# A change to a kernel

A Trainium2 kernel in raw Bass. Each change is traced through the code before it is run; then its result is given, and at the end why.

## The inputs

From the reference program:

~~~python
D_MODEL = 1024
BATCH = 1
SEQ = 256
DEPTH = 2
GRID_W = 64
NA_HEADS = 8
NA_HEAD_DIM = 64
NA_WIN_R = 8
NA_WIN_C = 16
NA_W = NA_HEADS * NA_HEAD_DIM
MLA_HEADS = 4
MLA_Q_RANK = 384
MLA_KV_RANK = 256
MLA_NOPE = 128
MLA_ROPE = 64
MLA_V = 128
MLA_QK = MLA_NOPE + MLA_ROPE
MLA_W = MLA_HEADS * MLA_V
GQA_HEADS = 8
GQA_KV_HEADS = 2
GQA_HEAD_DIM = 64
GQA_WINDOW = 128
GQA_Q_W = GQA_HEADS * GQA_HEAD_DIM
GQA_KV_W = GQA_KV_HEADS * GQA_HEAD_DIM
BLOCK = 128
N_BRANCH = 3
D_FF = 2816
CONV_W = 3
ROPE_THETA = 10000.0
EPS = 1e-6
NEG_INF = -1e30
IN_SPLITS = (3 * NA_W, MLA_Q_RANK, MLA_KV_RANK, MLA_ROPE, GQA_Q_W, 2 * GQA_KV_W, N_BRANCH * D_MODEL)
IN_W = 3 * NA_W + MLA_Q_RANK + MLA_KV_RANK + MLA_ROPE + GQA_Q_W + 2 * GQA_KV_W + N_BRANCH * D_MODEL
DEEPNORM_ALPHA = (2 * DEPTH) ** 0.25
DEEPNORM_BETA = (8 * DEPTH) ** -0.25
LN_EPS = 1e-5
ROPE_THETA_2 = 500000.0
ROPE_FRACTION = 4
RWKV_HEAD_DIM = 64
RWKV_DIM = D_MODEL // 2
RWKV_HEADS = RWKV_DIM // RWKV_HEAD_DIM
def setup_inputs(seed=0):
    out = dict(first_inputs(seed))
    for name, value in second_inputs(seed + 1).items():
        if name != "x":
            out[name + "_2"] = value
    return out
def setup_inputs(seed=0):
    import zlib
    import numpy as np
    out = dict(_drawn_inputs(seed))
    spreads = {}
    factors = {'b_gate': 8.0,
     'na_rpb': 3.345,
     'mla_qa_g': 8.0,
     'mla_kva_g': 6.646,
     'gqa_sink': 8.0,
     'ab_w_up_2': 8.0,
     'ab_a0_2': 8.0,
     'ab_k_k_2': 59.435,
     'ab_k_a_2': 23.604,
     'ab_lnx_g_2': 28.43,
     'ab_lnx_b_2': 26.437}
    for name, (base, spread) in spreads.items():
        noise = np.random.default_rng([zlib.crc32(name.encode()), seed]).standard_normal(out[name].shape)
        drawn = base * np.exp(spread * noise) if base else spread * noise
        out[name] = __import__('jax').numpy.asarray(drawn.astype(out[name].dtype))
    for name, factor in factors.items():
        out[name] = (out[name] * factor).astype(out[name].dtype)
    return out
~~~

## The kernel

This version passes the check below. Parts that the changes do not touch are left out, as marked.

~~~python
from contextlib import ExitStack
import numpy as np
import concourse.bass as bass
from concourse import mybir
F32 = mybir.dt.float32
F32R = mybir.dt.float32r
ALU = mybir.AluOpType
ACT = mybir.ActivationFunctionType
AX = mybir.AxisListType
P = 128
T = 256
D = 1024
# ... lines 13 to 19 left out
HALF = 512
# ... lines 21 to 72 left out
    at, cols, n = {}, [], 0
    for name in names:
        at[name] = (n, c[name].shape[1])
        cols.append(c[name])
        n += c[name].shape[1]
    return at, np.ascontiguousarray(np.concatenate(cols, axis=1).astype(np.float32))
# ... lines 79 to 96 left out
    at, n = {}, 0
    for key, name, _ in param_list():
        w = -(-PARAM_LEN[name] // P)
        at[key] = n
# ... lines 101 to 112 left out
    def up(self, name, *what, by=1):
        self.count[name] = self.count.get(name, 0) + by
        assert what not in self.named, what
        self.named[what] = (name, self.count[name])
        return self.sem(name)
    def same(self, what, as_):
        self.named[what] = self.named[as_]
    def at(self, *what):
        if self.table is None:
            return None, 0
        name, n = self.table[what]
        return self.sem(name), n
# ... lines 125 to 131 left out
    def wait_ge(self, sem, n):
        if n > 0 and n > self.done.get(sem.name, 0):
            self.done[sem.name] = n
            self.e.wait_ge(sem, n)
# ... lines 136 to 138 left out
        self.rings, self.at, self.of, self.back = {}, {}, {}, [0] * 8
        self.taken, self.takes = [0] * 8, 0
    def assign(self, **rings):
        self.rings, self.at = {k: sorted(r, key=lambda b: self.taken[b]) for k, r in rings.items()}, {k: 0 for k in rings}
    def take(self, w, key, ring="lin", readers=1):
# ... lines 144 to 160 left out
    def __init__(self, key, name, layer, rows, tiles, x, per_unit=None, kpart=None, xk=None, together=False, readers=1):
        self.key, self.name, self.layer, self.rows, self.tiles, self.x = key, name, layer, list(rows), tiles, x
# ... lines 163 to 168 left out
    def __init__(self, hi, lo, key, by_tokens=False):
        self.hi, self.lo, self.key, self.by_tokens = hi, lo, key, by_tokens
    def name(self, part, k, tb=1):
# ... lines 172 to 174 left out
HALVES = [np.arange(0, HALF), np.arange(HALF, D)]
def program(nc, dram, places, before):
# ... lines 177 to 179 left out
    up, at = sig.up, sig.at
# ... lines 181 to 192 left out
    X = sb(top, "X", [P, 2, D])
# ... lines 194 to 198 left out
    tst = sb(top, "tst", [P, 2, 20])
    diag = sb(top, "diag", [P, 2, P])
    spare = sb(top, "spare", [P, HALF])
# ... lines 202 to 210 left out
    def par_col(key, j=0):
# ... lines 212 to 228 left out
    def split_hi(e, w, u):
# ... lines 230 to 233 left out
        e.activation(whi[u % NHI][:, 0:n], raw[u % NRAW][:, 0:n], ACT.Copy).then_inc(up("w_hi", "whi", u))
# ... lines 235 to 258 left out
        if job.key not in unit_of:
# ... lines 260 to 278 left out
        ins = e.matmul(out, wl, x.hi[:, kk, :], start=False, stop=last)
# ... lines 280 to 329 left out
    def row_pe(e, w, job, j, pi, tb, q0=0, q1=None, ring="lin"):
        u, ks, _, _ = begin(job, j)[pi]
        x, key, n = job.x, (job.key, j, tb), len(job.tiles[j])
# ... lines 333 to 366 left out
        for tb in range(2):
# ... lines 368 to 370 left out
    def row_act(e, w, job, j, tb, dst):
        w.wait_ge(*at("full", (job.key, j, tb)))
        e.activation(dst, banks.tile((job.key, j, tb))[:, 0:len(job.tiles[j])], ACT.Copy).then_inc(banks.free((job.key, j, tb)))
# ... lines 374 to 404 left out
        for tb in range(2):
            ins = e.matmul(bank[:, tb * P:tb * P + P], nst[:, c + tb:c + tb + 1].broadcast_to([P, P]), ident, start=True, stop=True)
        ins.then_inc(banks.full(key))
    def root_act(e, w, n):
        i = w.next("norm")
        w.wait_ge(*at("stats", i))
        e.activation(nst[:, 0:2], banks.tiles[STAT][:, 2:4], ACT.Sqrt, bias=eps_rms, scale=1.0 / (n * P)).then_inc(up("root", "root", i))
        sig.same(("stat_read", i), ("root", i))
    def root_dve(e, w):
        i = w.next("norm")
        w.wait_ge(*at("root", i))
        e.reciprocal(nst[:, 2:4], nst[:, 0:2]).then_inc(up("rinv", "rinv", i))
    def rms_pe(e, w):
        i = w.next("norm")
        spread_pe(e, w, 2, ("spread", i), at("rinv", i))
    def rms_dve(e, w, src, n, gkey, lo, hi, key, keep=None):
# ... lines 421 to 441 left out
    def rms_act(e, w, n, hi, key, keep=None):
        for k in range(n):
            d = scr[k % NSCR][:, :] if keep is None else keep[:, k, :]
            w.wait_ge(*at(key, "d", k))
            e.activation(hi[:, k, :], d, ACT.Copy).then_inc(up("h_hi", key, "hi", k))
    def rms_pool(e, w, n, lo, hi, key, keep=None):
# ... lines 448 to 451 left out
    def x_half(j, tb):
        return X[:, tb, HALF * j:HALF * j + HALF]
    def res_dve(e, w, job, j, tb, scale, need=None):
# ... lines 455 to 457 left out
        x, out = x_half(j, tb), banks.tile((job.key, j, tb))[:, :]
        if scale == 1.0:
            e.tensor_tensor(x, x, out, ALU.add).then_inc(banks.free((job.key, j, tb)))
        else:
            e.scalar_tensor_tensor(x, x, scale, out, ALU.mult, ALU.add).then_inc(banks.free((job.key, j, tb)))
    def rms_sum_act(e, w, key, j, tb, need):
        s = tst[:, tb, :]
# ... lines 465 to 468 left out
        e.activation(spare[:, :], x_half(j, tb), ACT.Square, accum_out=s[:, j:j + 1]).then_inc(up("sums", "spare", n))
        w.wait_ge(*at("spare", n))
        if j == 0:
            e.activation(s[:, 2:3], s[:, 0:1], ACT.Identity, bias=eps_rms, scale=1.0 / D).then_inc(up("sums", key, "sum0", tb))
        else:
            w.wait_ge(*at(key, "sum0", tb))
            e.activation(s[:, 3:4], s[:, 1:2], ACT.Sqrt, bias=s[:, 2:3], scale=1.0 / D).then_inc(up("x_root", key, "root", tb))
    def rms_diag_dve(e, w, key, tb):
        s = tst[:, tb, :]
        w.wait_ge(*at(key, "root", tb))
        e.reciprocal(s[:, 4:5], s[:, 3:4]).then_inc(up("x_rinv", key, "rinv", tb))
        w.wait_ge(*at(key, "rinv", tb))
        e.tensor_scalar(diag[:, tb, :], ident, s[:, 4:5], None, ALU.mult).then_inc(up("diag", key, "diag", tb))
    def ln_stats_dve(e, w, key, j, tb, need):
        w.wait_ge(*at(*need))
        e.bn_stats(tst[:, tb, 6 + 6 * j:12 + 6 * j], x_half(j, tb)).then_inc(up("bn", key, "bn", j, tb))
        if j == 1:
            w.wait_ge(*at(key, "bn", 0, tb))
            w.wait_ge(*at(key, "bn", 1, tb))
            e.bn_aggr(tst[:, tb, 0:2], tst[:, tb, 6:18]).then_inc(up("bn", key, "mean", tb))
    def ln_root_act(e, w, key, tb):
        s = tst[:, tb, :]
        w.wait_ge(*at(key, "mean", tb))
        e.activation(s[:, 3:4], s[:, 1:2], ACT.Sqrt, bias=eps_ln).then_inc(up("x_root", key, "root", tb))
    def ln_scale_dve(e, w, key, tb):
        s = tst[:, tb, :]
        w.wait_ge(*at(key, "root", tb))
        e.reciprocal(s[:, 4:5], s[:, 3:4]).then_inc(up("x_rinv", key, "rinv", tb))
        w.wait_ge(*at(key, "rinv", tb))
        e.scalar_tensor_tensor(s[:, 5:6], s[:, 0:1], -1.0, s[:, 4:5], ALU.mult, ALU.mult).then_inc(up("x_rinv", key, "offset", tb))
        e.tensor_scalar(x_half(0, tb), x_half(0, tb), s[:, 0:1], s[:, 4:5], ALU.subtract, ALU.mult).then_inc(up("x_n", key, "xn", 0, tb))
    def ln_scale_act(e, w, key, tb):
        s = tst[:, tb, :]
        w.wait_ge(*at(key, "offset", tb))
        e.activation(x_half(1, tb), x_half(1, tb), ACT.Identity, bias=s[:, 5:6], scale=s[:, 4:5]).then_inc(up("x_n_act", key, "xn", 1, tb))
    def turn_x_pe(e, w, key, kind, tb):
        for q in range(4):
            bank = banks.take(w, ("xt", key, tb, q))
            for g in range(2):
                f = 2 * q + g
                out, x = bank[:, g * P:g * P + P], X[:, tb, f * P:f * P + P]
# ... lines 510 to 515 left out
            ins.then_inc(banks.full(("xt", key, tb, q)))
# ... lines 517 to 520 left out
    def h_act(e, w, key, tb):
        for q in range(4):
            w.wait_ge(*at(key, "d", q, tb))
            e.activation(pair(Hh, q, tb), h_scr(q), ACT.Copy).then_inc(up("h_hi", key, "hi", 2 * q, tb))
            sig.same((key, "hi", 2 * q + 1, tb), (key, "hi", 2 * q, tb))
    def h_dve(e, w, key, gkey, bkey, tb):
        for n in range(5):
            if n < 4:
                bank = banks.tile(("xt", key, tb, n))
                if tb:
                    w.wait_ge(*at(key, "lo", 2 * n, 0))
                w.wait_ge(*at("full", ("xt", key, tb, n)))
                for g in range(2):
                    f, out, x = 2 * n + g, scr[n][:, g * P:g * P + P], bank[:, g * P:g * P + P]
                    if bkey is None:
                        ins = e.tensor_scalar(out, x, par_col(gkey, f), None, ALU.mult)
                    else:
                        ins = e.tensor_scalar(out, x, par_col(gkey, f), par_col(bkey, f), ALU.mult, ALU.add)
                ins.then_inc(banks.free(("xt", key, tb, n)))
                sig.same((key, "d", n, tb), ("free", ("xt", key, tb, n)))
            if n:
                q = n - 1
                w.wait_ge(*at(key, "hi", 2 * q, tb))
                e.tensor_tensor(pair(Hl, q, tb), h_scr(q), pair(Hh, q, tb).bitcast(F32), ALU.subtract).then_inc(up("h_lo", key, "lo", 2 * q, tb))
                sig.same((key, "lo", 2 * q + 1, tb), (key, "lo", 2 * q, tb))
    def gains_act(e, w, n):
        if n:
            w.wait_ge(*at("x_ready", n - 1, 1))
        k = 2 if n else 1
        e.dma_start(gains[:, 0:k, :], dram["gains"][:, n, 0:k, :]).then_inc(up("ld_g", "gains", n, by=16), 16)
    def gains_pool(e, w, key, n, tb, plus):
        x = X[:, tb, :]
        w.wait_ge(*at("gains", n))
        w.wait_ge(*at("full", ("xt", key, tb, 3)))
        if plus:
# ... lines 556 to 567 stand in the diff
        w.wait_ge(*at(key, "mean", tb))
        for j in range(2):
            e.scalar_tensor_tensor(x_half(j, tb), x_half(j, tb), s[:, 0:1], gains[:, 0, HALF * j:HALF * j + HALF], ALU.subtract, ALU.mult).then_inc(up("x_n", key, "xn", j, tb))
        w.wait_ge(*at(key, "root", tb))
        e.reciprocal(s[:, 4:5], s[:, 3:4]).then_inc(up("x_rinv", key, "rinv", tb))
        w.wait_ge(*at(key, "rinv", tb))
        for j in range(2):
            w.wait_ge(*at(key, "xn", j, tb))
            e.scalar_tensor_tensor(x_half(j, tb), x_half(j, tb), s[:, 4:5], gains[:, 1, HALF * j:HALF * j + HALF], ALU.mult, ALU.add).then_inc(up("result", "result", j, tb))
    def end_pe(e, w, job, key, kind):
        blocks = row_blocks(job)
        for b in blocks[:-1]:
            row_pe(e, w, job, *b)
        if kind != "last":
            turn_x_pe(e, w, key, kind, 0)
        row_pe(e, w, job, *blocks[-1])
    def end_act(e, w, job, key, kind):
        last = last_unit(job)
        for n, (j, tb) in enumerate(row_done(job)):
            ahead_to(e, w, split_hi, begun[(job.key, 0)][-1] + AHEAD_HI if n < 2 and len(begun[(job.key, 0)]) > 1 else last + AHEAD_HI if n == 3 else last - 1 + AHEAD_HI)
            if n == (2 if len(begun[(job.key, 0)]) > 1 else 0):
                e.activation(nst[:, 12:13], eps_rms, ACT.Sqrt)
# ... lines 590 to 597 left out
    def end_dve(e, w, job, key, kind, gkey, bkey, scale, need=None):
        last = last_unit(job)
        for n, (j, tb) in enumerate(row_done(job)):
            ahead_to(e, w, split_lo, begun[(job.key, 0)][-1] + AHEAD_LO if n < 2 and len(begun[(job.key, 0)]) > 1 else last + AHEAD_LO if n == 3 else last - 1 + AHEAD_LO)
            res_dve(e, w, job, j, tb, scale, need)
# ... lines 603 to 614 left out
        def __init__(self, key, ctx, cos, sin, perm, table, tmp=None):
# ... lines 616 to 632 left out
    def rot_act(e, w, job, j, tn):
# ... lines 634 to 638 left out
        e.activation(tn.raw[n % 2][:, :], banks.tile((job.key, j))[:, 0:T], ACT.Copy).then_inc(banks.free((job.key, j)))
# ... lines 640 to 645 left out
    def turn_dve(e, w, job, j, tn, place):
# ... lines 647 to 651 left out
        dst, scale = place(j)
        w.wait_ge(*at("full", ("perm", job.key, j)))
        e.scalar_tensor_tensor(tmp, banks.tile(("perm", job.key, j))[:, 0:T], scale, tn.sin, ALU.mult, ALU.mult).then_inc(banks.free(("perm", job.key, j)))
        e.scalar_tensor_tensor(z, z, scale, tn.cos, ALU.mult, ALU.mult).then_inc(up("rot_cos", "cos", tn.key, n))
        w.wait_ge(*at("free", ("perm", job.key, j)))
        w.wait_ge(*at("cos", tn.key, n))
        e.tensor_tensor(dst, z, tmp, ALU.add).then_inc(up("rot", "turned", tn.key, n))
        sig.same(("rotated", job.key, j), ("turned", tn.key, n))
    class Attn:
        def __init__(self, key, heads, s_ring, t_ring, small, pairs=None):
            self.key, self.heads, self.s_ring, self.t_ring, self.small, self.pairs = key, heads, s_ring, t_ring, small, pairs
            self.n, self.ng = len(heads), len(heads[0]["qk"])
        def buf(self, i, g):
            return self.s_ring[(i * self.ng + g) % len(self.s_ring)]
    def head(**kw):
        return dict(dict(qk=[None], masks=None, tables=[], sink=None, plus=False), **kw)
    def scores_pe(e, w, a, i):
        h = a.heads[i]
        for g in range(a.ng):
# ... lines 671 to 673 left out
            h["qk"][g](e, bank).then_inc(banks.full((a.key, "s", i, g)))
# ... lines 675 to 677 left out
    def masked_dve(e, w, a, i):
# ... lines 679 to 681 left out
        for what in h["tables"]:
            w.wait_ge(*at(*what))
        for g in range(a.ng):
            bank = banks.tile((k, "s", i, g))
            w.wait_ge(*at("full", (k, "s", i, g)))
            if h["masks"] is None:
                e.tensor_reduce(mn, bank[:, :].rearrange("p (a k) -> p a k", a=2), AX.X, ALU.min).then_inc(up("least", k, "least", i))
# ... lines 689 to 693 left out
            for qb in range(2):
                init = h["sink"] if h["sink"] is not None else -3.0e38 if h["plus"] else 3.0e38 if g == 0 else mn[:, qb:qb + 1]
                if g:
                    w.wait_ge(*at(k, "min", i, g - 1, qb))
                ins = e.tensor_tensor_reduce(S[:, o:o + ww[qb]], bank[:, o:o + ww[qb]], h["masks"][g][qb], 1.0, init, ALU.add, ALU.max if h["plus"] else ALU.min, mn[:, qb:qb + 1])
# ... lines 699 to 704 left out
            if h["plus"]:
# ... lines 706 to 710 left out
    def weights_dve(e, w, a, i):
# ... lines 712 to 715 left out
        if h["sink"] is not None:
            w.wait_ge(*at(k, "exps", i))
            e.tensor_tensor(l, l, st[:, c, 6:8], ALU.add).then_inc(up("total", k, "total", i))
            w.wait_ge(*at(k, "total", i))
        elif a.ng == 3:
            w.wait_ge(*at(k, "exps", i))
            e.tensor_tensor(l, st[:, c, 6:8], st[:, c, 8:10], ALU.add).then_inc(up("total", k, "total0", i))
            w.wait_ge(*at(k, "total0", i))
            e.tensor_tensor(l, l, st[:, c, 10:12], ALU.add).then_inc(up("total", k, "total", i))
            w.wait_ge(*at(k, "s_free", i, 1))
            e.tensor_tensor(S0[:, 0:tot], S0[:, 0:tot], a.buf(i, 2)[:, 0:tot], ALU.add).then_inc(up("s_add", k, "s_free", i, 2))
# ... lines 727 to 739 left out
    def scores_act(e, w, a, i):
# ... lines 741 to 743 left out
        for g in range(a.ng):
# ... lines 745 to 749 left out
            for qb in range(2):
                src = S if h["masks"] is not None else banks.tile((k, "s", i, g))
                acc = st[:, c, 2 + qb:3 + qb] if a.ng == 1 else st[:, c, 6 + 2 * g + qb:7 + 2 * g + qb]
                ins = e.activation(S[:, o:o + ww[qb]], src[:, o:o + ww[qb]], ACT.Exp, bias=st[:, c, qb:qb + 1], scale=1.0 if h["plus"] else -1.0, accum_out=acc)
# ... lines 754 to 759 left out
        if h["sink"] is not None:
            for qb in range(2):
                ins = e.activation(st[:, c, 6 + qb:7 + qb], h["sink"], ACT.Exp, bias=st[:, c, qb:qb + 1], scale=-1.0)
            ins.then_inc(up("exps", k, "exps", i))
    def scores_pool(e, w, a, i):
# ... lines 765 to 767 left out
        e.tensor_tensor(S0[:, 0:tot], S0[:, 0:tot], a.buf(i, 1)[:, 0:tot], ALU.add).then_inc(up("s_add_pool", a.key, "s_free", i, 1))
# ... lines 769 to 779 left out
    def headturn_act(e, w, a, i):
# ... lines 781 to 785 left out
        e.activation(a.t_ring[i % len(a.t_ring)][:, 0:n], banks.tile((a.key, "t", i))[:, 0:n], ACT.Copy).then_inc(banks.free((a.key, "t", i)))
# ... lines 787 to 790 left out
        for what in h["vneeds"]:
# ... lines 792 to 797 left out
    def values_act(e, w, a, i):
        y, c = a.heads[i]["out"]
        w.wait_ge(*at(a.key, "weighed", i))
        e.activation(y.hi[:, c, :], banks.tile((a.key, "v", i))[:, 0:T], ACT.Copy).then_inc(up("y_hi", y.key, "hi", c))
# ... lines 802 to 814 left out
        for i, ins in zip(two(n), last):
# ... lines 816 to 836 left out
    def pair_values_act(e, w, a, n):
        y, c, k, ps = pair_out(a, n)
        w.wait_ge(*at(a.key, "weighed", two(n)[1]))
        e.activation(y.hi[:, c:c + k, :], ps, ACT.Copy).then_inc(up("y_hi", y.key, "hi", c))
# ... lines 841 to 888 left out
    class Mixer:
        def __init__(self, l):
# ... lines 891 to 940 left out
            def halves(Q, K):
                def qk(e, bb):
# ... lines 943 to 946 left out
                return qk
            heads = []
            for h in range(8):
                heads.append(head(masks=[[self.bias[:, h, 0, :], self.bias[:, h, 1, :]]], widths=[T, T], d=64,
                                  needs=[("free", (self.q.key, h // 2)), ("free", (self.k.key, h // 2))], tables=[("rpb", l, rq) for rq in range(4)], plus=True,
# ... lines 952 to 955 left out
            for c in range(2):
                def qk(e, bb, c=c):
# ... lines 958 to 964 left out
                pairs.append(qk)
# ... lines 966 to 1053 left out
        def act(self, e, w):
# ... lines 1055 to 1062 left out
            for what, *i in self.first:
                if what in ("scores", "turns", "weights", "values"):
                    pair_act(e, w, self.na, what, *i)
                elif what == "lat":
# ... lines 1067 to 1070 left out
                    e.activation(dst, banks.tile((self.lat.key, j))[:, 0:T], ACT.Copy).then_inc(banks.free((self.lat.key, j)))
# ... lines 1072 to 1083 left out
                elif what == "vg":
                    ahead_act(e, w, self.vg, 0)
                    w.wait_ge(*at("full", (self.vg.key, 0)))
                    e.activation(self.gvt[:, :], banks.tile((self.vg.key, 0))[:, 0:T], ACT.Copy).then_inc(banks.free((self.vg.key, 0)))
                else:
                    w.wait_ge(*at("full", ("gvt", l)))
                    e.activation(self.gv[:, :, :], banks.tile(("gvt", l))[:, 0:T].rearrange("p (a c) -> p a c", a=2), ACT.Copy).then_inc(banks.free(("gvt", l)))
# ... lines 1091 to 1109 left out
        def bias_sp(self, e, w, rq):
            l = self.l
            w.wait_ge(*at("full", ("xt", f"n1{l}", 1, 3)))
# ... lines 1113 to 1115 left out
        def tables_sp(self, e, w):
            w.wait_ge(*at("full", ("xt", f"n1{self.l}", 1, 3)))
# ... lines 1118 to 1120 left out
        def branch_act(self, e, w, what, br, j):
# ... lines 1122 to 1129 left out
            elif br == 2:
                w.wait_ge(*at("gate_free", self.l, 16 + j))
                e.activation(self.y0[:, j, :], self.mg[:, j, :], ACT.Copy).then_inc(up("m_hi", self.merged.key, "hi", j))
# ... lines 1133 to 1195 left out
        def pool(self, e, w):
            l = self.l
            w.wait_ge(*at("full", ("xt", f"n1{l}", 1, 3)))
# ... lines 1199 to 1202 left out
            for what, br, j in [s for s in self.second + self.rest if s[0] == "br"]:
                if br:
# ... lines 1205 to 1207 left out
                    e.tensor_tensor(self.mg[:, j, :], self.mg[:, j, :], scr[i % NSCR][:, :], ALU.add).then_inc(up("merge", "gate_free", l, i))
    class Ffn:
        def __init__(self, l):
            self.l = l
            with ExitStack() as s1:
                fh, fl = sb(s1, "fh", [P, 22, T], F32R), sb(s1, "fl", [P, 22, T], F32R)
                self.ab = ring(s1, "ab", 4, [P, 2, T])
                self.rows = sb(s1, "rows", [P, 2, HALF])
# ... lines 1216 to 1223 left out
            self.next = f"n1{l + 1}" if l == 0 else "nf", f"norm1_g{l + 1}" if l == 0 else "final_g"
# ... lines 1225 to 1234 left out
        def act(self, e, w):
            l, k = self.l, self.f.key
            first_rows_act(e, w, self.first, self.rows)
            for p in range(23):
                if p < 22:
                    m = self.order[p]
                    for g in range(2):
# ... lines 1242 to 1246 left out
                        e.activation(self.ab[p % 4][:, g, :], banks.tile((self.up_.key, j))[:, 0:T], ACT.Identity,
                                     bias=par_col(f"conv_b{l}", f), scale=par_col(f"conv1_{l}", f)).then_inc(up("conv", "conv", l, j))
                if p:
# ... lines 1250 to 1253 left out
                    e.activation(self.f.hi[:, m, :], A[:, 0, :], ACT.Copy).then_inc(up("f_hi", k, "hi", m))
            end_act(e, w, self.down, self.next[0], "rms")
        def dve(self, e, w):
            l = self.l
            ahead_dve(e, w, self.first, 0)
            for p in range(23):
                if p < 22:
                    m = self.order[p]
                    for g in range(2):
# ... lines 1263 to 1266 left out
                        e.scalar_tensor_tensor(A[:, 1:T], out[:, 0:T - 1], par_col(f"conv0_{l}", f), A[:, 1:T], ALU.mult, ALU.add).then_inc(up("conv_dve", "conv0", l, j))
                        w.wait_ge(*at("conv0", l, j))
                        e.scalar_tensor_tensor(A[:, 0:T - 1], out[:, 1:T], par_col(f"conv2_{l}", f), A[:, 0:T - 1], ALU.mult, ALU.add).then_inc(banks.free((self.up_.key, j)))
# ... lines 1270 to 1279 left out
    class Mlp:
        def __init__(self, l):
            self.l = l
            with ExitStack() as s1:
                fh, fl = sb(s1, "gh", [P, 32, T], F32R), sb(s1, "gl", [P, 32, T], F32R)
                self.r, self.low = ring(s1, "relu", 4, [P, T]), ring(s1, "low", 4, [P, T])
                self.rows = sb(s1, "rows", [P, 2, HALF])
            self.f = Split(fh, fl, f"g{l}")
            self.w1 = Job(f"w1{l}", "mlp_w1_2", l, range(8), pieces(0, 4096), Split(Hh, Hl, f"l1{l}", True))
            self.first = Job(f"mfirst{l}", "mlp_w1_2", l, range(8), [np.arange(0, HALF)], Split(Hh, Hl, f"l1{l}", True), per_unit=1, kpart=4)
# ... lines 1290 to 1301 left out
        def act(self, e, w):
            first_rows_act(e, w, self.first, self.rows)
            for p in range(len(self.order) + 1):
                if p < len(self.order):
                    j = self.order[p]
                    ahead_act(e, w, self.w1, j)
                    if j >= 4:
# ... lines 1309 to 1311 left out
                        e.activation(self.low[p % 4][:, :], banks.tile((self.w1.key, j))[:, T:2 * T], ACT.Copy).then_inc(up("low", "low", self.l, j))
                if p:
                    j = self.order[p - 1]
                    w.wait_ge(*at("squared", self.l, j))
                    e.activation(self.f.hi[:, j, :], self.r[(p - 1) % 4][:, :], ACT.Copy).then_inc(up("f_hi", self.f.key, "hi", j))
            gains_act(e, w, 2 + 2 * self.l)
            end_act(e, w, self.w2, *self.next[0:2])
        def dve(self, e, w):
            ahead_dve(e, w, self.first, 0)
            for p, j in enumerate(self.order):
# ... lines 1322 to 1329 left out
                else:
                    w.wait_ge(*at("low", self.l, j))
                    e.tensor_tensor(R, self.low[p % 4][:, :], out, ALU.add).then_inc(banks.free((self.w1.key, j)))
# ... lines 1333 to 1335 left out
            end_dve(e, w, self.w2, *self.next, ALPHA, ("x_ready", 1 + 2 * self.l))
        def pool(self, e, w):
            for p, j in enumerate(self.order):
                if p in (8, 11, 14, 17):
                    gains_pool(e, w, f"l1{self.l}", 1 + 2 * self.l, (p - 8) // 6, (p - 8) // 3 % 2)
                w.wait_ge(*at(self.f.key, "hi", j))
                e.tensor_tensor(self.f.lo[:, j, :], self.r[p % 4][:, :], self.f.hi[:, j, :].bitcast(F32), ALU.subtract).then_inc(up("f_lo", self.f.key, "lo", j))
    class Rwkv:
        def __init__(self, key):
# ... lines 1345 to 1369 left out
            self.cW = gains[:, 1, 0:sum(w for _, w in atW.values())]
# ... lines 1371 to 1377 left out
            self.qk = Job("moqk", "ab_w_in_2", 0, range(8), pieces(1824, 2848), H)
# ... lines 1379 to 1385 left out
            for h in range(4):
                def qk(e, ps, h=h):
                    e.matmul(ps[:, 0:P], self.Q[:, h, 0:P], self.K[:, h, 0:P], start=True, stop=True)
                    return e.matmul(ps[:, P:P + T], self.Q[:, h, P:T], self.K[:, h, :], start=True, stop=True)
                heads.append(head(qk=[qk], masks=[[cz[:, 0:P], cz[:, T:2 * T]]], widths=[P, T], tables=[("cM",)], d=P,
# ... lines 1391 to 1393 left out
            early = [("z", n) for n in range(7, 12)] + [("qk", j) for j in range(8)] + [("qk_end", 7)]
            late = [("att", 0), ("z", 12), ("att", 1), ("z", 13), ("att", 2), ("z", 14)]
            self.steps = [("z", n) for n in range(7)]
            for s in range(14):
                self.steps += [("prep", s), early[s]]
            self.steps += late + [("prep", 14), ("att", 3), ("prep", 15), ("att", 4), ("prep", 16), ("att", 5), ("prep", 17), ("att", 6), ("prep", 18)]
        def beside_pe(self, e, w, what, i):
            if what == "z":
                tile_pe(e, w, self.z, i)
            elif what == "qk":
                rot_pe(e, w, self.qk, i, self.tn)
            elif what == "qk_end":
                turn_pe(e, w, self.qk, i, self.tn)
            else:
                if i < 4:
                    scores_pe(e, w, self.moba, i)
                if 0 <= i - 2 < 4:
                    headturn_pe(e, w, self.moba, i - 2)
                if 0 <= i - 3 < 4:
                    values_pe(e, w, self.moba, i - 3)
        def beside_act(self, e, w, what, i):
            if what == "z":
                ahead_act(e, w, self.z, i)
# ... lines 1417 to 1422 stand in the diff
                    scores_act(e, w, self.moba, i)
                if 0 <= i - 2 < 4:
                    headturn_act(e, w, self.moba, i - 2)
                if 0 <= i - 3 < 4:
                    values_act(e, w, self.moba, i - 3)
        def beside_dve(self, e, w, what, i):
            if what == "z":
                ahead_dve(e, w, self.z, i)
                j = self.order[i]
                zj = self.Z[:, j, 1:T + 1]
                w.wait_ge(*at("dz", i))
                e.scalar_tensor_tensor(zj, self.dz[i % 2][:, :], par_col("ab_shift_mix_2", j), zj, ALU.mult, ALU.add).then_inc(up("z", "z", j))
                sig.same(("zn", i), ("z", j))
            elif what == "qk":
                place = lambda j: (self.Q[:, j, :] if j < 4 else self.K[:, j - 4, :], -(128.0 ** -0.5) if j < 4 else 1.0)
                rot_dve(e, w, self.qk, i, self.tn, place)
                if i == 7:
                    self.last_place = place
            elif what == "qk_end":
                turn_dve(e, w, self.qk, i, self.tn, self.last_place)
            else:
                if i < 4:
# ... lines 1445 to 1515 left out
        def prep_act(self, e, w, s):
# ... lines 1517 to 1530 left out
            elif s == 6:
                w.wait_ge(*at("cs"))
                w.wait_ge(*at("end"))
                e.activation(ex, cs, ACT.Exp, scale=-KAPPA).then_inc(up("decay", "ex"))
                w.wait_ge(*at("cs_before"))
                e.activation(sg, sg, ACT.Exp, scale=-KAPPA).then_inc(up("decay", "ex_before"))
            elif s == 7:
                w.wait_ge(*at("FC1"))
                e.activation(self.FC[:, :, 0:3], self.end[:, :, 0:3], ACT.Exp, scale=-KAPPA).then_inc(up("decay", "FC"))
                e.activation(cs, cs, ACT.Exp, scale=KAPPA).then_inc(up("decay", "ex_inv"))
# ... lines 1541 to 1547 left out
            elif s in (12, 13):
                for c in ((0, 1), (2, 3))[s - 12]:
                    w.wait_ge(*at("AR_a"))
                    w.wait_ge(*at("full", ("lg", c)))
                    e.activation(self.gate[:, c, :], banks.tile(("lg", c))[:, 0:T], ACT.Copy).then_inc(banks.free(("lg", c)))
            elif s == 18:
                w.wait_ge(*at("BH"))
                w.wait_ge(*at("KH"))
                for tb in range(2):
                    w.wait_ge(*at("full", ("tok", "Vt", tb)))
                    for c2 in range(2):
                        r = slice(64 * c2, 64 * c2 + 64)
                        ins = e.activation(self.VU[r, 2 * tb + c2, :], banks.tile(("tok", "Vt", tb))[r, :], ACT.Copy)
                    ins.then_inc(banks.free(("tok", "Vt", tb)))
        def prep_dve(self, e, w, s):
# ... lines 1563 to 1565 left out
            if s == 5:
# ... lines 1567 to 1569 left out
                e.tensor_tensor_scan(fl2(cs), fl2(ex), fl2(sg), 0.0, ALU.mult, ALU.add).then_inc(up("prep", "scan"))
# ... lines 1571 to 1610 left out
            elif s in (12, 13):
                for c in ((0, 1), (2, 3))[s - 12]:
                    w.wait_ge(*at("k_a", c))
                    e.scalar_tensor_tensor(K[:, c, :], aa[:, c, :], 1.0, K[:, c, :], ALU.add, ALU.mult).then_inc(up("prep", "k2", c))
# ... lines 1615 to 1630 left out
        def prep_pool(self, e, w, s):
# ... lines 1632 to 1641 left out
            elif s == 6:
                w.wait_ge(*at("cs"))
                e.tensor_tensor(self.end[:, :, 0:3], cs4[:, :, 0:3, 63], self.mid[:, :, 1:4], ALU.add).then_inc(up("prep_pool", "end"))
                e.memset(self.FC[:, :, 3:4], 1.0).then_inc(up("prep_pool", "FC1"))
            elif s == 11:
                w.wait_ge(*at("kka"))
                for c in range(4):
                    e.tensor_scalar(aa[:, c, :], aa[:, c, :], -1.0, par_col("ab_k_a_2", c), ALU.add, ALU.mult).then_inc(up("prep_pool", "k_a", c))
            elif s in (15, 16):
                c2 = s - 15
                w.wait_ge(*at("free", ("bon", c2)))
                for f in (2 * c2, 2 * c2 + 1):
                    e.tensor_scalar(self.bonus[:, f, :], self.bonus[:, f, :], par_col("ab_lnx_b_2", f), None, ALU.add).then_inc(up("prep_pool", "bonus", f))
# ... lines 1655 to 1696 left out
        def ends_act(self, e, w, c):
            w.wait_ge(*at("full", ("bk", c)))
            e.activation(self.BKt[:, c, :], banks.tile(("bk", c))[:, :], ACT.Copy).then_inc(banks.free(("bk", c)))
# ... lines 1700 to 1755 left out
        def norm_act(self, e, w, tb, s):
            tt = slice(P * tb, P * tb + P)
            yv, sv, g8 = self.KH[:, :, tt], self.sq[:, :, tt], self.gst[:, tb, :]
            if s == 1:
# ... lines 1760 to 1762 left out
                e.activation(g8, banks.tile(("yvar", tb))[:, 0:8], ACT.Sqrt, bias=eps_gn, scale=1.0 / 64).then_inc(banks.free(("yvar", tb)))
            elif s >= 3:
                f = s - 3
                w.wait_ge(*at("ygated", tb, f))
                e.activation(Hh[:, f, tt], yv[:, f, :], ACT.Copy).then_inc(up("ry_hi", "yrwkv", "hi", f, tb))
        def norm_dve(self, e, w, tb, s):
            tt = slice(P * tb, P * tb + P)
            yv, g8 = self.KH[:, :, tt], self.gst[:, tb, :]
            if s == 0:
                w.wait_ge(*at("full", ("ymean", tb)))
                ps = banks.tile(("ymean", tb))[:, :].rearrange("p (f t) -> p f t", f=4)
                e.scalar_tensor_tensor(yv, ps, -1.0 / 64, yv, ALU.mult, ALU.add).then_inc(banks.free(("ymean", tb)))
# ... lines 1775 to 1782 left out
            else:
# ... lines 1784 to 1787 left out
                e.scalar_tensor_tensor(y1, y1, par_col("ab_lnx_g_2", f), self.bonus[:, f, tt], ALU.mult, ALU.add).then_inc(up("ynorm", "ybonus", tb, f))
# ... lines 1789 to 1797 left out
        def pe(self, e, w):
            banks.assign(lin=ALL, att=ALL)
            first_rows_pe(e, w, self.v, "nf", "rms")
# ... lines 1801 to 1816 left out
        def ob_dve(self, e, w, n):
            if n % 8 == 0:
                ahead_dve(e, w, self.ob, n // 8)
            if n % 4 == 3:
                res_dve(e, w, self.ob, n // 8, n // 4 % 2, ALPHA, ("x_ready", 0))
# ... lines 1822 to 1949 left out
        def lora_sp(self, e, w):
            w.wait_ge(*at("full", ("xt", "nf", 1, 3)))
# ... lines 1952 to 1958 left out
        def scan_act(self, e, w):
            self.fence(w)
            e.activation(nst[:, 12:13], eps_rms, ACT.Sqrt)
            for n in range(1, 7):
                for tbk in range(2):
                    for par in range(2):
                        w.wait_ge(*at("full", (f"pt{n - 1}", tbk, par)))
                        e.activation(self.XT[:, par, tbk, :, :], self.by_f((f"pt{n - 1}", tbk, par)), ACT.Copy).then_inc(banks.free((f"pt{n - 1}", tbk, par)))
# ... lines 1967 to 1970 left out
            for c in range(4):
                flip = slice(64 - 64 * (c % 2), 128 - 64 * (c % 2))
                w.wait_ge(*at("full", ("g", c)))
                e.activation(self.Gs[:, :, :], self.by_f(("g", c)), ACT.Copy).then_inc(banks.free(("g", c)))
# ... lines 1975 to 1977 left out
                e.activation(self.u_of(flip, c, 0), self.by_f(("u", c, 0))[flip], ACT.Copy).then_inc(banks.free(("u", c, 0)))
# ... lines 1979 to 1981 left out
                e.activation(self.KH[:, :, 64 * c:64 * c + 64], self.by_f(("by", c)), ACT.Copy).then_inc(banks.free(("by", c)))
# ... lines 1983 to 1997 left out
        def scan_dve(self, e, w):
# ... lines 1999 to 2006 left out
            for par in range(2):
                w.wait_ge(*at("free", ("tn", par)))
                e.tensor_tensor(flat(XX[:, par]), flat(XX[:, par]), wide("id64", 8), ALU.add).then_inc(up("inv", "XX", 0, 0, par))
# ... lines 2010 to 2015 left out
            for n in range(1, 6):
# ... lines 2017 to 2022 left out
                for tbk in range(2):
                    for par in range(2):
                        w.wait_ge(*at("full", (f"px{n}", tbk, par)))
                        e.tensor_tensor(XX[:, par, tbk, :, :], XX[:, par, tbk, :, :], self.by_f((f"px{n}", tbk, par)), ALU.add).then_inc(banks.free((f"px{n}", tbk, par)))
                        sig.same(("XX", n, tbk, par), ("free", (f"px{n}", tbk, par)))
                self.between_dve(e, w, n, 1)
            for c in range(4):
# ... lines 2030 to 2035 left out
                    self.norm_dve(e, w, 0, s)
                if c < 3:
                    w.wait_ge(*at("full", ("bs", c)))
                    if c == 0:
                        e.tensor_copy(S[:, :, :], self.by_f(("bs", c))).then_inc(banks.free(("bs", c)))
                    else:
                        w.wait_ge(*at("decayed", c - 1))
                        e.tensor_tensor(S[:, :, :], SF, self.by_f(("bs", c)), ALU.add).then_inc(banks.free(("bs", c)))
                    sig.same(("state", c), ("free", ("bs", c)))
                if c < 2:
                    w.wait_ge(*at("state", c))
                    e.tensor_tensor(SF, S[:, :, :], self.FC[:, :, c + 1:c + 2].broadcast_to([P, 4, 64]), ALU.mult).then_inc(up("decayed", "decayed", c))
                for s in self.beside_chunk(c, 2):
                    self.norm_dve(e, w, 0, s)
            for s in range(7):
                self.norm_dve(e, w, 1, s)
                if s < 3:
                    for n in (10 + 2 * s, 11 + 2 * s):
                        self.ob_dve(e, w, n)
        def pool(self, e, w):
            w.wait_ge(*at("full", ("xt", "nf", 1, 3)))
            e.memset(self.Z[:, :, 0:1], 0.0).then_inc(up("z0", "z0"))
# ... lines 2058 to 2065 stand in the diff
            for i, src in enumerate((self.KH, self.BH)):
                w.wait_ge(*at("KH") if i == 0 else at("BH"))
                w.wait_ge(*at("FC"))
                for f in range(4):
                    fb = self.FC[:, f, :].unsqueeze(2).broadcast_to([P, 4, 64])
                    o = self.ends[:, i, f, :].rearrange("p (k i) -> p k i", i=64)
                    ins = e.tensor_tensor(o, src[:, f, :].rearrange("p (k i) -> p k i", i=64), fb, ALU.mult)
                ins.then_inc(up("ends", "ends", i))
            for tb in range(2):
                for s in range(7):
                    self.norm_pool(e, w, tb, s)
    class Dilated:
        def __init__(self, key):
            H = Split(Hh, Hl, key, True)
            with ExitStack() as s1:
                self.cD = sb(s1, "cD", [P, sum(w for _, w in atD.values())])
                def CD(name):
                    o, w = atD[name]
                    return self.cD[:, o:o + w]
                yh, yl = sb(s1, "ydh", [P, 8, T], F32R), sb(s1, "ydl", [P, 8, T], F32R)
                S_ring, T_ring = ring(s1, "S", 9, [P, 384]), ring(s1, "T", 2, [P, 384])
                small = sb(s1, "small", [P, 6, 12])
# ... lines 2088 to 2090 left out
            self.qk = [Job(f"diqk{hg}", "c_w_in_2", 0, range(8), [np.arange(D * g + P * h, D * g + P * h + P) for h in range(4 * hg, 4 * hg + 4) for g in range(4)],
# ... lines 2092 to 2096 left out
            for h8 in range(8):
                hg, h = h8 // 4, h8 % 4
                Q, K, V = self.sets[hg]
                def qk(e, ps, g, Q=Q, K=K, h=h):
                    e.matmul(ps[:, 0:P], Q[:, 3 * h + g, 0:P], K[:, h, 0:P], start=True, stop=True)
                    return e.matmul(ps[:, P:P + T], Q[:, 3 * h + g, P:T], K[:, h, :], start=True, stop=True)
                heads.append(head(qk=[lambda e, ps, g=g, qk=qk: qk(e, ps, g) for g in range(3)],
# ... lines 2104 to 2107 left out
            fill = [("qk", (0, j)) for j in range(16)] + [("qend", (0,)), ("v", (0,)), ("v", (1,))]
            fill += [("qk", (1, j)) for j in range(16)] + [("qend", (1,))]
# ... lines 2110 to 2125 left out
        def place(self, hg):
            def at_(j):
                Q, K, _ = self.sets[hg]
# ... lines 2129 to 2131 left out
        def pe(self, e, w):
            banks.assign(lin=ALL, att=ALL)
            first_rows_pe(e, w, self.v[0], "l20", "ln")
            banks.assign(lin=SOME, att=ATT)
            for what, i in self.steps:
                if what == "qk":
                    rot_pe(e, w, self.qk[i[0]], i[1], self.tn)
# ... lines 2139 to 2141 left out
                elif what == "qend":
                    turn_pe(e, w, self.qk[i[0]], 15, self.tn)
# ... lines 2144 to 2154 left out
        def act(self, e, w):
            first_rows_act(e, w, self.v[0], self.sets[0][2])
            for what, i in self.steps:
                if what == "qk":
                    rot_act(e, w, self.qk[i[0]], i[1], self.tn)
# ... lines 2160 to 2163 left out
                elif what == "scores":
                    scores_act(e, w, self.att, *i)
                elif what == "headturn":
                    headturn_act(e, w, self.att, *i)
                elif what == "values":
                    values_act(e, w, self.att, *i)
                elif what == "wo" and i[0] % 4 == 0:
                    ahead_act(e, w, self.out[0], i[0] // 4)
            gains_act(e, w, 3)
            end_act(e, w, self.out[1], "l11", "ln")
        def turns_sp(self, e, w):
            w.wait_ge(*at("full", ("xt", "l20", 1, 3)))
            n_t = atD["dil0"][0]
            e.dma_start(self.cD[:, 0:n_t], dram["cD"][:, 0:n_t]).then_inc(up("ld_Dt", "cDt", by=16), 16)
        def masks_sp(self, e, w):
            n_t = atD["dil0"][0]
            e.dma_start(self.cD[:, n_t:], dram["cD"][:, n_t:]).then_inc(up("ld_D", "cD", by=16), 16)
        def loads_sp(self):
            return [self.turns_sp, self.masks_sp]
        def dve(self, e, w):
            ahead_dve(e, w, self.v[0], 0)
# ... lines 2185 to 2190 stand in the diff
                    turn_dve(e, w, self.qk[i[0]], 15, self.tn, self.place(i[0]))
                elif what == "scores":
                    scores_dve(e, w, self.att, *i)
                elif what == "values":
                    values_dve(e, w, self.att, *i)
                elif what == "wo":
                    n, = i
                    if n % 4 == 0:
                        ahead_dve(e, w, self.out[0], n // 4)
                    if n % 2:
# ... lines 2201 to 2210 stand in the diff
    mixers, ffns = [Mixer(l) for l in range(2)], [Ffn(l) for l in range(2)]
    gains = sb(top, "gains", [P, 2, D])
    mlps = [Mlp(l) for l in range(2)]
    rwkv, dil = Rwkv("nf"), Dilated("l20")
    def tensor_program(e):
        w = Waits(e)
        w.wait_ge(*at("c1"))
        w.wait_ge(*at("par"))
        banks.assign(lin=ALL, att=ALL)
        turn_x_pe(e, w, "n10", "rms", 0)
        for l in range(2):
            mixers[l].pe(e, w)
            ffns[l].pe(e, w)
        rwkv.pe(e, w)
        mlps[0].pe(e, w)
        dil.pe(e, w)
        mlps[1].pe(e, w)
    def scalar_program(e):
        w = Waits(e)
        w.wait_ge(*at("c1"))
        e.activation(nst[:, 12:13], eps_rms, ACT.Sqrt)
        for tb in range(2):
# ... lines 2233 to 2248 left out
        for tb in range(2):
# ... lines 2250 to 2271 left out
    def sync_program(e):
        w = Waits(e)
        e.dma_start(c1[:, :], dram["c1"]).then_inc(up("ld_c", "c1", by=16), 16)
        for tb in range(2):
            e.dma_start(X[:, tb, :], dram["x"][:, tb, :]).then_inc(up(f"ld_x{tb}", "x", tb, by=16), 16)
        e.dma_start(par[:, :], dram["par"]).then_inc(up("ld_p", "par", by=16), 16)
        for stage, job in ((mixers[0], mixers[0].q), (mixers[1], mixers[1].q), (rwkv, rwkv.z), (dil, dil.qk[0])):
# ... lines 2279 to 2281 left out
        for tb in range(2):
            for j in range(2):
                w.wait_ge(*at("result", j, tb))
                e.dma_start(dram["out"][:, tb, HALF * j:HALF * j + HALF], x_half(j, tb)).then_inc(up(f"st{j}{tb}", "stored", j, tb, by=16), 16)
        for tb in range(2):
# ... lines 2287 to 2311 left out
    for key, name, idx in param_list():
# ... lines 2313 to 2333 left out
def kernel(**inputs):
# ... lines 2335 to 2344 left out
    def tensors(nc, total):
        shapes = {"x": (P, 2, D), "c1": packs[0][1].shape, "cA": packs[1][1].shape, "cM": packs[2][1].shape,
                  "cW": packs[3][1].shape, "cD": packs[4][1].shape, "par": (P, atP[1]), "w": (total,),
                  "rpb": (2, 64, 8, 7, 64), "lora": (P, 3, 512), "gains": (P, 5, 2, D)}
# ... lines 2349 to 2367 left out
~~~

## The check

Each version is built for the chip and then run in the instruction-level simulator with its race detector on. The run must end, and the outputs must be finite and agree with the reference within bounds. A version can fail by a data race, a semaphore race, a deadlock, NaN or inf, wrong values, a read of memory that it has not written, or a refusal by the build. The simulator fills memory that was never written with NaN and refuses most reads of bytes that still belong to an earlier tile. The race detector takes semaphore waits and drains, with what follows from them, as order. Queue order serves between TensorE's matmuls and transposes, except in the row-tile case below; on another engine it does not order a compute instruction's write after an earlier compute instruction's read, whatever the distance. It also counts as data races, when nothing orders them, two engines on one PSUM bank and 32-partition quadrant, reads included; two matmuls from different row tiles of one tiling mode into one bank and quadrant; and two Pool instructions in which different Q7 cores both read or both write the same 16 partitions, the cores being counted from each operand's start partition. A wait on an engine's compute instruction covers its earlier compute instructions. Most reads of SBUF or PSUM bytes last written under another tensor's name are refused, padding included.

## Change 1, to the kernel above

~~~diff
--- before.py
+++ after.py
@@ -556,12 +556,24 @@
             w.wait_ge(*at(key, "gain", tb))
             e.tensor_tensor(x, x, gains[:, 1 if n else 0, :], ALU.add if n else ALU.mult).then_inc(up("x_ready", "x_ready", n, tb))
             return
-        if n == 0:
-            w.wait_ge(*at(key, "rinv", tb))
-            ins = e.tensor_scalar(x, x, tst[:, tb, 4:5], None, ALU.mult)
+        e.tensor_tensor(x, x, gains[:, 0, :], ALU.mult).then_inc(up("x_gain", key, "gain", tb))
+    def normed_act(e, w, key, tb):
+        x = X[:, tb, :]
+        w.wait_ge(*at("full", ("xt", key, tb, 3)))
+        w.wait_ge(*at(key, "rinv", tb))
+        e.activation(x, x, ACT.Copy, scale=tst[:, tb, 4:5]).then_inc(up("x_normed", key, "gain", tb))
+    def gains_dve(e, w, key, n, tb, plus, j):
+        x = x_half(j, tb)
+        g = gains[:, plus, HALF * j:HALF * j + HALF]
+        w.wait_ge(*at("gains", n))
+        w.wait_ge(*at("full", ("xt", key, tb, 3)))
+        if plus:
+            w.wait_ge(*at(key, "gain", tb, j))
+            ins = e.tensor_tensor(x, x, g, ALU.add)
+            if j:
+                ins.then_inc(up("x_ready_dve", "x_ready", n, tb))
         else:
-            ins = e.tensor_tensor(x, x, gains[:, 0, :], ALU.mult)
-        ins.then_inc(up("x_gain", key, "gain", tb))
+            e.tensor_tensor(x, x, g, ALU.mult).then_inc(up("x_gain_dve", key, "gain", tb, j))
     def result_dve(e, w, key, n, tb):
         s = tst[:, tb, :]
         w.wait_ge(*at("gains", n))
@@ -1417,6 +1429,8 @@
                 w.wait_ge(*at("full", ("z", i)))
                 e.activation(self.Z[:, self.order[i], 1:T + 1], banks.tile(("z", i))[:, 0:T], ACT.Copy).then_inc(banks.free(("z", i)))
             elif what == "qk":
+                if i in (1, 3):
+                    normed_act(e, w, "nf", i // 2)
                 rot_act(e, w, self.qk, i, self.tn)
             elif what == "att":
                 if i < 4:
@@ -2058,8 +2072,8 @@
             for what, i in self.steps:
                 if what == "prep":
                     self.prep_pool(e, w, i)
-                elif what == "qk" and 1 <= i < 5:
-                    gains_pool(e, w, "nf", 0, (i - 1) // 2, (i - 1) % 2)
+                elif what == "qk" and i in (2, 4):
+                    gains_pool(e, w, "nf", 0, i // 2 - 1, 1)
                 else:
                     self.beside_pool(e, w, what, i)
             self.fence(w)
@@ -2185,6 +2199,9 @@
             for what, i in self.steps:
                 if what == "qk":
                     rot_dve(e, w, self.qk[i[0]], i[1], self.tn, self.place(i[0]))
+                    if i[0] and 4 <= i[1] < 12:
+                        n = i[1] - 4
+                        gains_dve(e, w, "l20", 2, n // 4, n // 2 % 2, n % 2)
                 elif what == "v":
                     ahead_dve(e, w, self.v[1], 0)
                 elif what == "qend":
@@ -2201,10 +2218,6 @@
                         res_dve(e, w, self.out[0], n // 4, n // 2 % 2, ALPHA, ("x_ready", 2))
             end_dve(e, w, self.out[1], "l11", "ln", "ln1_g_21", "ln1_b_21", 1.0)
         def pool(self, e, w):
-            for tb in range(2):
-                w.wait_ge(*at("full", (self.qk[0].key, 2 + tb)))
-                for plus in range(2):
-                    gains_pool(e, w, "l20", 2, tb, plus)
             for what, i in self.steps:
                 if what == "scores":
                     scores_pool(e, w, self.att, *i)
~~~

### Trace

**Step 1. Hunks in order.**
- `gains_pool`: the `n == 0` non-plus branch goes. What remains is the plus branch and a multiply by `gains[:, 0, :]` on semaphore `x_gain`.
- `normed_act` (new): ScalarE scales `X[:, tb, :]` in place by `tst[:, tb, 4:5]`. It names `(key, "gain", tb)` on a new semaphore `x_normed`.
- `gains_dve` (new): VectorE multiplies or adds one half of X by a half of `gains`, on new semaphores `x_gain_dve` and `x_ready_dve`.
- `beside_act`: calls `normed_act` for "nf" at qk 1 and 3.
- Rwkv `pool`: `gains_pool(..., 1)` at qk 2 and 4 only.
- Dilated `dve`: calls `gains_dve` at `qk (1, 4..11)`.
- Dilated `pool`: the four `gains_pool` calls and two `full` waits go.

**Step 2. Remaining uses of `gains_pool`.** With n = 0 and plus = 1, the code waits on `(key, "gain", tb)` and then runs `tensor_tensor(x, x, gains[:, 0, :], ALU.mult)`, because `1 if n else 0` is 0 and the op is mult. The "plus" call for nf is thus the gain multiply, and the missing half is x times rinv, which `normed_act` does. Mlp calls it with n = 1 and n = 3 for both plus values; their multiply is the unconditional line that is left. No printed caller reaches it with n = 0 and plus = 0.

**Step 3. Rwkv loop by hand.** `early` holds z 7..11, qk 0..7 and qk_end. ScalarE at qk 1 gives `1 // 2 = 0`, and at qk 3 gives `3 // 2 = 1`. Pool at qk 2 gives `2 // 2 - 1 = 0`, and at qk 4 gives 1. Each tb gets one scale and one multiply. `("qk", 1)` and `("qk", 3)` now fall to `beside_pool`, whose body is left out. The old code already sent qk 0, 5, 6 and 7 there, so the `what` value is one it handles; whether it treats 1 or 3 specially cannot be seen.

**Step 4. Is `normed_act` ordered against earlier X accesses?** It waits on `full ("xt", "nf", tb, 3)`. The PE finishes matmuls in program order, so the reads of all four q for that tb are finished. VectorE's writes of X came before those reads. ScalarE's own `Square` read of X needs more than queue order: it feeds `sums`, then `root`, then `rinv`, and `w.wait_ge(*at(key, "rinv", tb))` closes that chain. Pool then waits on `x_normed` before it reads and writes the same bytes.

**Step 5. The scalar operand `tst[:, tb, 4:5]`.** The writer is `e.reciprocal(s[:, 4:5], s[:, 3:4])` in `rms_diag_dve`, named `(key, "rinv", tb)`, which is exactly the name waited on. Could a later write race this new ScalarE read? The next write is the reciprocal in `ln_scale_dve`, after a wait on `(key, "root", tb)`. That is a later ScalarE compute instruction, and a wait on an engine's compute instruction covers its earlier compute ones. The rewrite is ordered.

**Step 6. Legality of the activation.** It is fp32, SBUF to SBUF, with 1024 elements per partition. The Trainium skill's ScalarE page gives scale as an immediate or a `[128,1]` per-partition pointer, and says copy is in every table set. The bias stays at its default. The same page does not single out Copy as refusing a pointer scale, though the table page says Copy gets its own operand handling in the back end. `ln_scale_act` shows a pointer scale with Identity only, so a small doubt stays over the builder.

**Step 7. Can ScalarE block at qk 1?** Both awaited events come before h of nf is complete, and the z tiles use that h. Neither event needs anything after qk 1, so there is no cycle. Pool at qk 2 waits on ScalarE at qk 1, and nothing that ScalarE does up to there depends on Pool's qk 2. `("gains", 0)` is waited on by Pool as before.

**Step 8. Dilated loop by hand.** With i[0] = 1:
- i[1] = 4: n = 0, tb 0, multiply, j 0.
- i[1] = 5: n = 1, tb 0, multiply, j 1.
- i[1] = 6: n = 2, tb 0, add, j 0, waiting on `(l20, "gain", 0, 0)`.
- i[1] = 7: n = 3, add, j 1, incrementing `x_ready 2, 0`.
- i[1] = 8: n = 4, tb 1, multiply, j 0.
- i[1] = 11: n = 7, tb 1, add, j 1, incrementing `x_ready 2, 1`.

`gains[:, plus, ...]` takes gain in row 0 and bias in row 1, as `gains[:, 1 if n else 0, :]` did. The names are unique, so the assert in `up` holds.

**Step 9. Is the missing increment on add j = 0 a hole?** The readers are `res_dve` with `("x_ready", 2)` and `gains_act(e, w, 3)` waiting on `("x_ready", 2, 1)`. Both wait on the j = 1 add, which comes later in the same VectorE queue and covers the j = 0 add. The four final reads of `gains` are therefore finished before ScalarE's DMA overwrites it.

**Step 10. VectorE writes against earlier X accesses.** Half 0 was last written by `ln_scale_dve` and half 1 by `ln_scale_act`. PE read both, and the wait on `("xt", "l20", tb, 3)` covers those reads. Gains rows 0 and 1 arrive under `("gains", 2)`, issued in `mlps[0]` after `x_ready 1, 1`. Both inputs start at partition 0, so the quadrant hang condition does not arise.

**Step 11. Does a VectorE wait on its own semaphore come before the increment?** `res_dve` for `("wo", (n,))` now waits on an increment from VectorE's own queue. If a "wo" step whose `res_dve` waits for `("x_ready", 2, 1)` stood before `qk (1, 11)`, VectorE would hang. The merge at lines 2110 to 2125 is left out. The printed `fill` puts all of `qk (1, j)` right after the v steps, and no "wo" is in those two lines, so any later appended one follows qend (1). The order is probable, not shown.

**Step 12. Semaphores.** `x_normed` has only ScalarE increments; `x_gain_dve` and `x_ready_dve` have only VectorE ones. Pool's `x_ready` now counts six events instead of eight, and `at` looks values up by name. No wait can be met by another engine's increments. Three new names are needed; the total in use is not printed.

**Step 13. What the removed Pool block ordered.** Its `full (qk0, 2 + tb)` waits only paced Pool. `scores_pool` has its own waits, partly left out. Pool's last Mlp reads are covered by the `f_lo` names that PE consumes before l20 exists, so buffers reused in Dilated do not lean on the old `x_ready 2`.

**Step 14. Weighing.** No certain fault is found. Remaining doubts are the unseen place of "wo" and the builder's view of Copy with a pointer scale. The riskiest new access is the in-place ScalarE write of X, closed by `w.wait_ge(*at("full", ("xt", key, tb, 3)))` together with the `rinv` wait. The forecast is a pass, with a hang as the next likeliest outcome.

Verdict before the run: it passes the check (chance of passing: 85 in 100).

### Result

The version passed the check. It also gave the right result on a Trainium2 chip.

## Why change 1 passed

A near version deadlocked:

~~~text
DeadlockException: Deadlock detected!
simulate(): machine quiescent with 71 timeline(s) still parked — deadlock:
  core 0 I-14308: parked on SemWait { wait: SyncWait { sync_type: semaphore, id: 120, ant_name: Some("b_full1"), wait_mode: sem_ge_imm, wait_value: Some(84), wait_reg: None }, receive_overhead_ns: 8 }
  core 0 I-17484: parked on SemWait { wait: SyncWait { sync_type: semaphore, id: 192, ant_name: Some("b_x_ready"), wait_mode: sem_ge_imm, wait_value: Some(3), wait_reg: None }, receive_overhead_ns: 7 }
[cut]
~~~

From that version to this one:

~~~diff
--- before.py
+++ after.py
@@ -572,5 +572,5 @@
             ins = e.tensor_tensor(x, x, g, ALU.add)
             if j:
-                ins.then_inc(up("x_ready", "x_ready", n, tb))
+                ins.then_inc(up("x_ready_dve", "x_ready", n, tb))
         else:
             e.tensor_tensor(x, x, g, ALU.mult).then_inc(up("x_gain_dve", key, "gain", tb, j))
~~~

The easiest place to break was the naming of the moved `("x_ready", 2, tb)` event. `up` numbers an event with `self.count[name]` as the code is recorded, and waiters get that number from `at`. The number is right only if increments of one semaphore happen in recording order.

The passing version writes `ins.then_inc(up("x_ready_dve", "x_ready", n, tb))`, so VectorE counts its two events apart from Pool's six. This rule comes from the code.

The near version used `"x_ready"` for both engines. If VectorE's events are recorded before Pool's, as the message suggests, they take 1 and 2, and Pool's `("x_ready", 0, 0)` takes 3. Pool's first two events then bring the semaphore only to 2.

The message shows `b_x_ready` parked at wait value 3. Likely this is VectorE in `res_dve` under `ob_dve`, which passes `("x_ready", 0)`. Every further increment, VectorE's own for n = 2 and Pool's for n = 1 and 3, would come only after this wait: Pool's wait on `("xt", key, tb, 3)` of a later norm, which needs the residual held back here. The park on `b_full1` at 84 is likely downstream; the message names neither engine.

The data order is kept by `normed_act`'s waits on `("xt", key, tb, 3)` and `(key, "rinv", tb)`. The passing version also ran right on the chip; no chip run of the near one is shown.

The trace in hindsight. Step 12 decided it: it gave each new semaphore a single incrementing engine and counted Pool's `x_ready` at six, which recounts as n = 0, 1, 3 times two token blocks. It did not spell out that values follow recording order, the point on which the near version failed.

Steps 3, 11 and 13 leaned on left-out lines: `beside_pool`, the merge that places "wo", and parts of `scores_pool`. Step 7 also took it that z uses the nf h, whose job line is not printed. The result settles step 6's doubt, since the build accepted `ACT.Copy` with a pointer scale, and step 11's, since VectorE did not hang.

To carry over. When an event moves to another engine in a kernel that numbers semaphore values as code is recorded, check that no semaphore is now incremented by two engines whose recording order differs from their running order.
